# A change to a kernel

A Trainium2 kernel in Tile for eight cores. Each change is traced through the code before it is run; then its result is given, and at the end why.

## The inputs

From the reference program:

~~~python
D_MODEL = 2048
BATCH = 1
SEQ = 256
DEPTH = 2
CHUNK = 64
Q_BLOCK = 128
N_MIXERS = 2
N_ATTN_LAYERS = (DEPTH + 1) // 2
N_GDN_LAYERS = DEPTH // 2
RMS_EPS = 1e-6
DIFF_HEADS = D_MODEL // 256
DIFF_HEAD_DIM = 128
DIFF_QK_DIM = 2 * DIFF_HEADS * DIFF_HEAD_DIM
DIFF_V_DIM = DIFF_HEADS * 2 * DIFF_HEAD_DIM
LAMBDA_STD = 0.1
GDN_HEAD_DIM = 128
GDN_QK_HEADS = D_MODEL // 128
GDN_V_HEADS = 2 * GDN_QK_HEADS
GDN_REPEAT = GDN_V_HEADS // GDN_QK_HEADS
GDN_KEY_DIM = GDN_QK_HEADS * GDN_HEAD_DIM
GDN_VALUE_DIM = GDN_V_HEADS * GDN_HEAD_DIM
GDN_CONV = 4
GDN_IN_DIM = 2 * GDN_KEY_DIM + 2 * GDN_VALUE_DIM + 2 * GDN_V_HEADS
D_FF = ((8 * D_MODEL // 3 + 127) // 128) * 128
FFN_CONV = 3
kernel_name = 'hybrid_diffattn_gdn_convffn'
~~~

The reference program's inputs, by name, type and shape, before any split over the cores:

~~~text
x: bfloat16 [1, 256, 2048]
mixer_norm: bfloat16 [2, 2048]
ffn_norm: bfloat16 [2, 2048]
diff_w_qkv: bfloat16 [1, 2048, 6144]
diff_q_norm: bfloat16 [1, 128]
diff_k_norm: bfloat16 [1, 128]
diff_lambda_q1: bfloat16 [1, 128]
diff_lambda_k1: bfloat16 [1, 128]
diff_lambda_q2: bfloat16 [1, 128]
diff_lambda_k2: bfloat16 [1, 128]
diff_subln: bfloat16 [1, 256]
diff_w_o: bfloat16 [1, 2048, 2048]
gdn_w_in: bfloat16 [1, 2048, 12352]
gdn_conv_w: bfloat16 [1, 4, 8192]
gdn_A_log: bfloat16 [1, 32]
gdn_dt_bias: bfloat16 [1, 32]
gdn_norm: bfloat16 [1, 128]
gdn_w_out: bfloat16 [1, 4096, 2048]
ffn_w_up: bfloat16 [2, 2048, 11008]
ffn_conv_w: bfloat16 [2, 3, 11008]
ffn_conv_b: bfloat16 [2, 11008]
ffn_w_down: bfloat16 [2, 5504, 2048]
~~~

## The kernel

This version passes the check below. Parts that the changes do not touch are left out, as marked.

~~~python
import numpy as np
import ml_dtypes
from concourse import mybir
import concourse.bass as bass
A = mybir.AluOpType
F = mybir.ActivationFunctionType
BF = mybir.dt.bfloat16
FH = mybir.dt.float16
FP = mybir.dt.float32
X_ = mybir.AxisListType.X
AXES = ("core_a", "core_b", "hbm")
def input_shard_spec():
    return {
        "diff_w_o": (None, None, AXES),
        "ffn_w_down": (None, None, AXES),
        "gdn_w_out": (None, None, AXES),
        "ffn_norm": (None, AXES),
    }
def _consts():
    j = np.arange(128)[:, None]
    i = np.arange(128)[None, :]
    us = (j < i).astype(np.float32)
# ... lines 23 to 26 left out
    cb = np.concatenate([np.eye(128), us, -30000.0 * (j > i), m32, m32.T, o64.T, o128.T, np.tile(np.eye(32), (4, 1)), ui], axis=1).astype(ml_dtypes.bfloat16)
# ... lines 28 to 35 left out
def kernel(tc, ins, outs):
    nc = tc.nc
    V, S, T, P = nc.vector, nc.scalar, nc.tensor, nc.gpsimd
    GRP = [list(range(8))]
# ... lines 40 to 47 left out
    def nosync(a, b):
        tc.add_manual_dep(a.ins, b.ins.name,
                          mybir.DependencyInfo(mybir.DependencyClass.NoSync, mybir.DependencyReason.DATA), reason="order")
    def table(name):
        p = S.preload_act_table_set(name)
        for u in tab["users"]:
            nosync(p, u)
        tab["pre"], tab["users"] = p, []
    def tact(*a, **k):
        i = S.activation(*a, **k)
        nosync(i, tab["pre"])
        tab["users"].append(i)
        return i
    def wdma(o, i):
        d = nc.sync.dma_start(out=o, in_=i)
        if gate[0] is not None:
            tc.add_manual_dep(d.ins, gate[0].ins.name,
                              mybir.DependencyInfo(mybir.DependencyClass.Sync, mybir.DependencyReason.DATA),
                              reason="gate")
    with tc.sbuf_pool(name="sb", bufs=1) as pool, tc.psum_pool(name="pp", bufs=1) as pp:
        def sb(name, shape, dt=BF):
            return pool.tile(shape, dt, name=name)
        def bk(i, name, shape=(128, 512), dt=FP):
            return pp.tile(list(shape), dt, name=name, tag="b%d" % i, bufs=1)
# ... lines 72 to 74 left out
        WZ = sb("WZ", [128, 16, 512])
        UP = sb("UP", [128, 16, 1392])
        DN = sb("DN", [128, 6, 8, 256])
        BIG = sb("BIG", [128, 6, 8, 256])
        XTS = [sb("XT", [128, 2, 8, 256]), B1[:, 8192:12288].rearrange("p (a r c) -> p a r c", a=2, r=8)]
        XT = XTS[1]
# ... lines 81 to 96 left out
        wba = sb("wba", [128, 16, 8])
# ... lines 98 to 127 left out
        for n, nm in enumerate(("q1", "k1", "q2", "k2")):
# ... lines 129 to 145 left out
        UPALL = [(n, j, g) for j in range(2) for n, gs in (("A", (0, 1)), ("B", (0, 1)), ("R", (0,))) for g in gs]
        def load_up(l, parts=UPALL):
            d = ins["ffn_w_up"][l].rearrange("(r j p) c -> j p r c", p=128, j=2)
            u = UP[:].rearrange("p (r j) c -> j p r c", j=2)
            for n, j, g in parts:
                if n == "R":
                    wdma(u[j][:, :, 688:752], d[j][:, :, bass.ds(pid * 688 + 6128, 64)])
                    continue
                rs = slice(g * 4, g * 4 + 4)
                for c0, c1, o, dd in (((0, 384, 0, 0), (0, 384, 752, 5504)) if n == "A" else
                                      ((384, 688, 0, 0), (384, 640, 752, 5504))):
                    wdma(u[j][:, rs, o + c0:o + c1], d[j][:, rs, bass.ds(pid * 688 + dd + c0, c1 - c0)])
        def load_dn(l, pieces=(0, 1, 2, 3, 4, 5)):
            d = ins["ffn_w_down"][l].rearrange("(r q) c -> r q c", q=688)
            for t in pieces:
                if t == 5:
                    for r in range(8):
                        wdma(DN[r * 16:(r + 1) * 16, 5, 0:3, :], d[r, 640:688, :].rearrange("(c p) n -> p c n", p=16))
                    continue
                for rg in range(2):
                    rs = slice(rg * 4, rg * 4 + 4)
                    wdma(DN[:, t, rs, :], d[rs, t * 128:(t + 1) * 128, :].rearrange("r p c -> p r c"))
        win = ins["gdn_w_in"][0].rearrange("(k p) c -> p k c", p=128)
        def load_small(n):
            with nc.allow_non_contiguous_dma("gates"):
                if n == 0:
                    wdma(wba[:, :, 0:4], win[:, :, bass.ds(pid * 4 + 12288, 4)])
                    return
                wdma(wba[:, :, 4:8], win[:, :, bass.ds(pid * 4 + 12320, 4)])
                wdma(adt[:, 0, :], ins["gdn_A_log"][0:1, bass.ds(pid * 4, 4)].partition_broadcast(128))
                wdma(adt[:, 1, :], ins["gdn_dt_bias"][0:1, bass.ds(pid * 4, 4)].partition_broadcast(128))
# ... lines 177 to 184 left out
        V.tensor_copy(C0[:], ps[:, 0:16])
        def split(nm, v, shape):
            t = sb(nm, [128, 2] + shape)
            V.tensor_copy(t[:, 0], v)
            V.tensor_tensor(t[:, 1], v, t[:, 0], op=A.subtract)
            return t
# ... lines 191 to 195 left out
        def dsb(shape, dt=BF):
            n = int(np.prod(shape)) * (2 if dt == FP else 1)
            v = dnf[:, dno[0]:dno[0] + n]
            dno[0] += n
            if dt != BF:
                v = v.bitcast(dt)
            return v
# ... lines 203 to 237 left out
        def proj(n, ks):
            for k in ks:
                for t in range(2):
                    if n == 2:
                        l_, r_ = h0[:, k, t * 128:(t + 1) * 128], wqkv[:, k, 512:768]
                    else:
                        l_, r_ = wqkv[:, k, n * 256 + t * 128:n * 256 + (t + 1) * 128], h0[:, k, :]
                    T.matmul(pqkv[n][:, t * 256:(t + 1) * 256], l_, r_, start=(k == 0 and t == 0), stop=(k == 15),
                             skip_group_check=True)
# ... lines 247 to 297 left out
        QB = ((1, slice(128, 384)), (0, slice(0, 128)))
# ... lines 299 to 334 left out
        def warm(n):
            for _ in range(n):
                T.matmul(pwarm[:], identb, wqkv[:, 0, 0:512], start=True, stop=True)
        oT = sb("oT", [128, 2, 256])
        def block(outs_, n):
            c = tc.collective(replica_groups=GRP, shared_outs=outs_, sems=n)
            return c, c.__enter__()
        def xouts(z):
            return [XTS[z][:, 0], XTS[z][:, 1], stalls[z][:]]
        blk, cc = block([BIG[:, 0], BIG[:, 1]] + xouts(0), 5)
        if True:
# ... lines 346 to 362 left out
            for t in (1, 0):
                cc.wait_inc(cc.sems[1 - t], 16, acquire=[BIG[:, t]])
        table("silu_and_others")
        warm(5)
# ... lines 367 to 369 left out
        for n in range(7):
            lo = n * 128 if n < 5 else (624 if n == 5 else 560)
            w = 64 if n == 5 else 128
            T.transpose(pc[0:w, n * 16:(n + 1) * 16], V2[:, lo:lo + w], identb[0:16, 0:16])
        V.tensor_copy(C2[:, 0:5, :], pc[:, 0:80].rearrange("p (a b) -> p a b", b=16))
# ... lines 375 to 379 left out
        V.tensor_copy(C3[:], pc3[:, 0:32].rearrange("p (a b) -> p a b", b=4))
        wqk = B3[:].rearrange("p (k c) -> p k c", k=16)
        wv = B1[:, 0:8192].rearrange("p (k c) -> p k c", k=16)
        wout = B2[:].rearrange("p (k c) -> p k c", k=32)
        wout_d = ins["gdn_w_out"][0].rearrange("(k p) c -> p k c", p=128)
        def load_qk(n):
            for kg in range(4):
                ks = slice(kg * 4, kg * 4 + 4)
                wdma(wqk[:, ks, n * 256:(n + 1) * 256], win[:, ks, bass.ds(pid * 256 + n * 2048, 256)])
        def load_v(kgs=(0, 1, 2, 3)):
            for kg in kgs:
                ks = slice(kg * 4, kg * 4 + 4)
                wdma(wv[:, ks, :], win[:, ks, bass.ds(pid * 512 + 4096, 512)])
        def load_z():
            for kg in range(4):
                ks = slice(kg * 4, kg * 4 + 4)
                wdma(WZ[:, ks, :], win[:, ks, bass.ds(pid * 512 + 8192, 512)])
        def load_wout():
            for kg in range(4):
                wdma(wout[:, kg * 8:kg * 8 + 8, :], wout_d[:, kg * 8:kg * 8 + 8, :])
        def hook_a(i):
            gate[0] = i
            load_up(0, UPALL[5:])
        def hook_up0(i):
            gate[0] = i
            load_dn(0)
        def hook_b(i):
            gate[0] = i
            load_qk(1)
        def hook_q(i):
            gate[0] = i
            load_qk(0)
            wdma(cb[:, 128:1056], cbd[:, 128:1056])
            stq.append(i)
        stq = []
        xo = sb("xo", [128, 2, 256], FP)
        xg = sb("xg", [128, 2, 256])
        xog = sb("xog", [128, 2, 256], FP)
        sq = sb("sq", [128, 2, 256])
        st = sb("st", [128, 2], FP)
        stsum = sb("stsum", [128, 2], FP)
        rT = sb("rT", [128, 2], FP)
        rB = sb("rB", [128, 256], FP)
        def mix_down(cc, sems, z, nm, ktiles, gcol, first, early_a=None, early_b=None, hook=None, hook_at=0, hook2=None, hook3=None):
            pms = [bk(6 + m, "pd%s%d" % (nm, m), (128, 256)) for m in range(2)]
            seen = [0, 0]
            tot = [sum(1 for q in ktiles if q[0] == m) for m in range(2)]
            XT, stall = XTS[z], stalls[z]
            if True:
                if first:
                    for m in range(2):
                        for t in range(2):
                            T.matmul(pms[m][:, t * 128:(t + 1) * 128], xown[:, t, m * 128:(m + 1) * 128], identb,
                                     start=(t == 0), stop=False, skip_group_check=True)
                def flush(m):
                    pm = pms[m]
                    if first:
                        i_ = V.tensor_scalar(xg[:, m, :], pm[:], gcol[m], None, op0=A.mult)
                        if hook2 and m == 1:
                            hook2(i_)
                    else:
                        V.scalar_tensor_tensor(xg[:, m, :], pm[:], gcol[m], xog[:, m, :], op0=A.mult, op1=A.add)
                    cc.remote_dma_broadcast_einops(XT[:, m], xg[:, m, :], remote_sem=sems[m], repeat="R p f -> S p R f")
                    if first:
                        S.activation(xo[:, m, :], pm[:], F.Copy)
                    else:
                        V.tensor_tensor(xo[:, m, :], pm[:], xo[:, m, :], op=A.add)
                    S.activation(sq[:, m, :], xo[:, m, :], F.Square)
                for (m, w, a, ts_) in ktiles:
                    i_ = T.matmul(pms[m][:, ts_], w[:, m * 128:(m + 1) * 128], a, start=(seen[m] == 0 and not first),
                             stop=(seen[m] == tot[m] - 1), skip_group_check=True)
                    if hook and m == 0 and seen[m] == hook_at:
                        hook(i_)
                    seen[m] += 1
                    if seen[m] == tot[m]:
                        flush(m)
                cc.wait_inc(sems[0], 16, acquire=[XT[:, 0]])
                if early_a:
                    early_a()
                pst = bk(6, "pst" + nm)
                for m in range(2):
                    for t in range(2):
                        T.matmul(pst[:, t:t + 1], sq[:, m, t * 128:(t + 1) * 128], onesb[:, 0:1],
                                 start=(m == 0 and t == 0), stop=(m == 1 and t == 1), skip_group_check=True)
                i_ = V.tensor_copy(st[:], pst[:, 0:2])
                if hook3:
                    hook3(i_)
                cc.remote_dma_broadcast_einops(stall[:], st[:], remote_sem=sems[2], repeat="R p f -> S p R f")
                if early_b:
                    early_b()
                cc.wait_inc(sems[1], 16, acquire=[XT[:, 1]])
                cc.wait_inc(sems[2], 16, acquire=[stall[:]])
        def next_xog(gcol):
            for m in range(2):
                S.activation(xog[:, m, :], xo[:, m, :], F.Copy, scale=gcol[m])
        def rstd_tok(z, hook=None):
            i_ = V.tensor_reduce(stsum[:], stalls[z][:].rearrange("p r t -> p t r"), X_, A.add)
            if hook:
                hook(i_)
            V.tensor_scalar(stsum[:], stsum[:], 1.0 / 2048, 1e-6, op0=A.mult, op1=A.add)
            return P.tensor_tensor(rT[:], stsum[:], nhalf[:, 0:2], op=A.pow)
        def rstd_row(nm):
            pr = bk(7, "pr" + nm)
            for t in range(2):
                i_ = T.matmul(pr[:, t * 128:(t + 1) * 128], rT[:, t:t + 1].broadcast_to([128, 128]), identf,
                         start=(t == 0), stop=(t == 1), skip_group_check=True)
            S.activation(rB[:], pr[:, 0:256], F.Copy)
            return i_
# ... lines 488 to 494 left out
        class Up:
            def __init__(self, l, nm):
                self.l, self.nm = l, nm
                self.banks = None
            def run(self, t, j):
# ... lines 500 to 504 left out
                for r in range(8):
                    k = r * 2 + j
                    for s in range(2 if t < 5 else 1):
                        lh = UP[:, k, s * 752 + t * 128: s * 752 + (t + 1) * 128] if t < 5 else UP[:, k, 624:752]
                        i_ = T.matmul(bank[:, s * 256:(s + 1) * 256], lh, XTS[0][:, j, r, :],
                                      start=(j == 0 and r == 0 and s == 0), stop=(j == 1 and r == 7),
                                      skip_group_check=True)
            def early_a(self):
                self.run(0, 0)
            def early_b(self):
                for t in range(1, 6):
                    self.run(t, 0)
            def finish(self, cc, hook=None, hook2=None):
                if True:
                    for t in range(6):
# ... lines 520 to 527 left out
                        if t >= 2:
                            cc.wait_inc(cc.sems[t - 2], 16, acquire=[BIG[:, t - 2]])
                    cc.wait_inc(cc.sems[4], 16, acquire=[BIG[:, 4]])
                    cc.wait_inc(cc.sems[5], 16, acquire=[BIG[:, 5, 0:3]])
            def evac(self, t, z, cc):
                l, bank = self.l, self.banks[t]
                u, a2, a1, a0 = ub[:, z], tb[:, z], tc1[:, z], tc0[:, z]
                if t < 5:
# ... lines 536 to 549 left out
                    V.tensor_tensor(act[:, t, :], sil[:, z, :], a2[:, 0], op=A.mult)
                    cc.remote_dma_broadcast_einops(BIG[:, t], act[:, t, :], remote_sem=cc.sems[t], repeat="R p f -> S p R f")
                else:
                    V.tensor_tensor(u[:, 0, 2:258], bank[:, 0:256], rB[:], op=A.mult)
                    for s in (1, 0):
                        p_ = slice(s * 64, s * 64 + 64)
                        col = lambda i: C2[p_, 5 + s, s * 8 + i:s * 8 + i + 1]
                        S.activation(a2[p_, 0], u[p_, 0, 2:258], F.Identity, scale=col(l * 3 + 2), bias=col(6 + l))
                        V.tensor_scalar(a1[p_, 0], u[p_, 0, 1:257], col(l * 3 + 1), None, op0=A.mult)
# ... lines 559 to 562 left out
                    i_ = V.tensor_tensor(act[0:64, t, :], sil[0:64, z, :], a2[0:64, 0], op=A.mult)
                    cc.remote_dma_broadcast_einops(BIG[:, t, 0:3], act[16:64, t, :], remote_sem=cc.sems[t],
                                                   repeat="R (c p) f -> S (R p) c f", sizes={"p": 16})
                    return i_
        def dn_tiles():
            return [(DN[:, t, r, :], BIG[:, t, r, :]) for t in range(6) for r in range(8 if t < 5 else 3)]
        def dn_order():
            a = [(0, n) for n in range(24)] + [(1, n) for n in range(8)] + [(0, n) for n in range(24, 32)]
            a += [(1, n) for n in range(8, 12)] + [(0, n) for n in range(32, 43)]
            return a + [(1, n) for n in range(12, 43)]
        ALL = slice(0, 256)
        acts = [BIG[:, t] if t < 5 else BIG[:, t, 0:3] for t in range(6)]
        def dn_seq():
            ts_ = dn_tiles()
            return [(m, ts_[n][0], ts_[n][1], ALL) for m, n in dn_order()]
        g1 = [C1[:, 12:13], C1[:, 13:14]]
        g2 = [C1[:, 10:11], C1[:, 11:12]]
        up0 = Up(0, "f0")
        mix_down(cc, cc.sems[2:5], 0, "a", [(m, wo[:, r * 2 + j, :], BIG[:, t, r, j * 128:(j + 1) * 128], slice(t * 128, (t + 1) * 128))
                       for m in range(2) for t in (1, 0) for j in range(2) for r in range(8)],
                 [C1[:, 8:9], C1[:, 9:10]], True, up0.early_a, up0.early_b, hook2=hook_a)
        blk.__exit__(None, None, None)
        blk, cc = block(acts + xouts(1), 9)
        up0.finish(cc, hook_up0, hook_b)
        next_xog(g1)
        korder = [r * 2 + j for j in range(2) for r in range(8)]
        XT2 = XTS[1]
        xk = lambda k: XT2[:, k % 2, k // 2, :]
        pair = {}
        def pairmm(nm, w, c0, todo):
            if nm not in pair:
                pair[nm] = bk({"k": 0, "q": 1, "v0": 4, "v1": 5}[nm], "pp" + nm)
            pm = pair[nm]
            for j, r, s_ in todo:
                T.matmul(pm[:, s_ * 256:(s_ + 1) * 256], w[:, r * 2 + j, c0 + s_ * 128:c0 + (s_ + 1) * 128],
                         XT2[:, j, r, :], start=(j == 0 and r == 0 and s_ == 0), stop=(j == 1 and r == 7),
                         skip_group_check=True)
        jrs = lambda js: [(j, r, s_) for j in js for r in range(8) for s_ in range(2)]
        mix_down(cc, cc.sems[6:9], 1, "b", dn_seq(), g1, False, lambda: pairmm("k", wqk, 256, jrs([0])), hook3=hook_q)
        blk.__exit__(None, None, None)
        table("natural_log_exp_and_others")
        bgf = BIG[:].rearrange("p a r c -> p (a r c)")
        m8 = lambda v: v.rearrange("p (m c) -> p m c", m=8)
        N_, NT, XF0, XF1, NO64, NO128, DTF = [m8(bgf[:, i * 1024:(i + 1) * 1024]) for i in range(7)]
        D64 = m8(bgf[:, 7168:7680])
        E64 = m8(bgf[:, 7680:8192])
        TT = m8(bgf[:, 8192:9216])
        Xc0, Xc1, XTc, Sc, Ec, STc, Fc, FTc = [m8(bgf[:, 9216 + i * 256:9472 + i * 256]) for i in range(8)]
        og = bgf[:, 9216:10240].rearrange("p (t h c) -> p t h c", t=2, h=4)
        ogT = bgf[:, 10240:11264].rearrange("p (t c) -> p t c", t=2)
        sgf = bgf[:, 11264:12288].bitcast(FP)
        b3o = [0]
        def gsb(*shape):
            n = int(np.prod(shape))
            v = dnf[:, b3o[0]:b3o[0] + n]
            b3o[0] += n
            if len(shape) == 2:
                return v.rearrange("p (a b) -> p a b", a=shape[0])
            return v.rearrange("p (a b c) -> p a b c", a=shape[0], b=shape[1])
        gu0 = sb("gu", [128, 2, 260], FH)
        gu1 = tb[:].rearrange("p a b c -> p (a b c)")[:, 0:520].rearrange("p (s c) -> p s c", s=2)
# ... lines 624 to 632 left out
        QK = gsb(2, 384)
        KD = gsb(4, 128)
        QD = gsb(4, 384)
# ... lines 636 to 639 left out
        DW = DN[:, 0:2].rearrange("p a r c -> p (a r c)").bitcast(FH).rearrange("p (n t c) -> p n t c", n=8, t=4)
        def diags(ns, eng):
            for n in ns:
                for tap in range(4):
                    i_ = eng.tensor_scalar(DW[:, n, tap, :], identh[:], C3[:, n, tap:tap + 1], None, op0=A.mult)
                    if eng is P:
                        tc.add_manual_dep(i_.ins, stq[0].ins.name,
                                          mybir.DependencyInfo(mybir.DependencyClass.Sync, mybir.DependencyReason.DATA),
                                          reason="after the exchange")
        diags((2, 3), V)
        diags((0, 1), P)
        for v_ in (XF0, XF1, TT, D64, DTF):
            V.memset(v_, 0.0)
        def hook_g(i):
            gate[0] = i
            load_v()
            load_z()
            load_wout()
            load_up(1)
        hook_g(V.tensor_reduce(stsum[:], stalls[1][:].rearrange("p r t -> p t r"), X_, A.add))
        lT = sb("lT", [128, 2], FP)
        tact(lT[:], stsum[:], F.Ln, scale=1.0 / 2048, bias=epst[:])
        tact(rT[:], lT[:], F.Exp, scale=-0.5)
        pairmm("k", wqk, 256, [(1, r, s_) for s_ in range(2) for r in range(8)])
        prg = bk(7, "prg")
        for t in range(2):
            T.matmul(prg[:, t * 128:(t + 1) * 128], stsum[:, t:t + 1].broadcast_to([128, 128]), identf,
                     start=(t == 0), stop=(t == 1), skip_group_check=True)
        pg = bk(2, "pg")
        for n, k in enumerate(korder):
            for t in range(2):
                T.matmul(pg[:, t * 8:(t + 1) * 8], xk(k)[:, t * 128:(t + 1) * 128], wba[:, k, :],
                         start=(n == 0 and t == 0), stop=(n == 15), skip_group_check=True)
        tact(rB[:], prg[:, 0:256], F.Ln, scale=1.0 / 2048, bias=epst[:])
        tact(rB[:], rB[:], F.Exp, scale=-0.5)
        cvp = bk(3, "cvk")
        def conv_mm(pc_, n, g, s_):
            for tap in range(4):
                T.matmul(pc_[:, s_ * 256:(s_ + 1) * 256], DW[:, n + s_, tap, :], g[:, s_, tap:tap + 256],
                         start=(s_ == 0 and tap == 0), stop=(tap == 3), skip_group_check=True)
        def evac(pm, g, s_):
            V.tensor_tensor(g[:, s_, 3:259], pm[:, s_ * 256:(s_ + 1) * 256], rB[:], op=A.mult)
        for s_ in range(2):
            evac(pair["k"], gu0, s_)
        gy = sb("gy", [128, 2, 8], FP)
        for t in range(2):
            V.tensor_scalar(gy[:, t, :], pg[:, t * 8:(t + 1) * 8], rT[:, t:t + 1], None, op0=A.mult)
        V.tensor_tensor(gy[:, :, 4:8], gy[:, :, 4:8], adt[:, 1:2, :].broadcast_to([128, 2, 4]), op=A.add)
        ge = sb("ge", [128, 2, 8], FP)
        V.tensor_scalar(ge[:, :, 0:4], gy[:, :, 0:4], -80.0, None, op0=A.max)
        V.scalar_tensor_tensor(ge[:, :, 4:8], gy[:, :, 4:8], -1.0, gy[:, :, 4:8], op0=A.mult, op1=A.max)
        ea = sb("ea", [128, 4], FP)
        tact(ge[:], ge[:], F.Exp, scale=-1.0)
        tact(ge[:], ge[:], F.Ln, bias=one1[:])
# ... lines 694 to 699 left out
        fills = []
        def fill(n=None, upto=None):
            while fills and (n is None or n > 0):
                f, c, tag = fills.pop(0)
                f()
                if n is not None:
                    n -= c
                if upto is not None and tag == upto:
                    break
        def later(f, c=1, tag=None):
            fills.append((f, c, tag))
        vq = [[(lambda p=p, q_=q_: pairmm("v%d" % p, wv, 256 * p, [q_])) for q_ in jrs([0, 1])] for p in range(2)]
        for q_ in jrs([0, 1]):
            later(lambda q_=q_: pairmm("q", wqk, 0, [q_]))
        for f in vq[0][:20]:
            later(f)
        fill(8)
        for s_ in range(2):
            conv_mm(cvp, 2, gu0, s_)
        fill(4)
        gsq = sil
        ls = sb("ls", [128, 2, 4], FP)
# ... lines 722 to 724 left out
        for s_ in range(2):
# ... lines 726 to 738 left out
        for p in range(2):
            T.matmul(pG[:, 8:12], ones1, gh[:, p, 0, :], start=False, stop=(p == 1), skip_group_check=True)
        nG = sb("nG", [128, 4, 2], FP)
        V.scalar_tensor_tensor(nG[:].rearrange("p h t -> p t h"), pG[:, 0:8].rearrange("p (t h) -> p t h", t=2), -1.0,
# ... lines 743 to 747 left out
        for hq in range(2):
            pb = bk(4 + hq, "pGb%d" % hq)
            pbs.append(pb)
            for b in range(4):
                h, t = 2 * hq + b // 2, b % 2
                for p in range(2):
                    T.matmul(pb[:, b * 128:(b + 1) * 128], gh[:, p, t, h:h + 1].broadcast_to([128, 128]), utri,
                             start=(b == 0 and p == 0), stop=False, skip_group_check=True)
            pb4 = pb[:].rearrange("p (b c) -> p b c", b=4)
            T.matmul(pb4, identb, negm.unsqueeze(1).broadcast_to([128, 4, 128]), start=False, stop=False, skip_group_check=True)
            for p in range(2):
                T.matmul(pb4, identb, nGh[:, p, hq * 4:hq * 4 + 4].unsqueeze(2).broadcast_to([128, 4, 128]),
                         start=False, stop=(p == 1), skip_group_check=True)
            tact(Dm[:, 2 * hq:2 * hq + 2].rearrange("p h t c -> p (h t c)"), pb[:], F.Exp)
            V.tensor_tensor(DmS[:, 2 * hq:2 * hq + 2].rearrange("p h t c -> p (h t) c"),
# ... lines 763 to 766 left out
        for hq in range(2):
            pk = bk(6 + hq, "pkk%d" % hq)
            T.matmul(pk[:, 0:256], qk[:, 2 + hq, 0:128], qk[:, 2 + hq, :], start=True, stop=True)
            T.matmul(pk[:, 256:384], qk[:, 2 + hq, 128:256], qk[:, 2 + hq, 128:256], start=True, stop=True)
            KKb.append(pk)
        for hq in range(2):
            pk = KKb[hq]
            for t in range(2):
                T.matmul(pls[:, hq * 2 + t:hq * 2 + t + 1], gsq[:, hq, t * 128:(t + 1) * 128], onesb[:, 0:1],
                         start=(hq == 0 and t == 0), stop=(t == 1), skip_group_check=True)
            if hq == 0:
                fill(6)
            V.tensor_scalar(ls[:, :, 2 + hq], pls[:, hq * 2:hq * 2 + 2], 1e-6, None, op0=A.add)
            V.reciprocal(rk2[:, :, hq], ls[:, :, 2 + hq])
            for t, c0 in ((0, 0), (1, 256)):
                V.scalar_tensor_tensor(N_[:, t * 4 + 2 * hq:t * 4 + 2 * hq + 2, :],
                                       pk[:, c0:c0 + 128].unsqueeze(1).broadcast_to([128, 2, 128]), rk2[:, t, hq:hq + 1],
                                       DmS[:, 2 * hq:2 * hq + 2, t, :], op0=A.mult, op1=A.mult)
        pGc = bk(0, "pGc")
        for h in range(4):
            for p in range(2):
                T.matmul(pGc[:, h * 128:(h + 1) * 128], gh[:, p, 1, h:h + 1].broadcast_to([128, 128]), utri,
                         start=(h == 0 and p == 0), stop=(p == 1), skip_group_check=True)
        for h in range(4):
            tact(Dc[:, h, :], pGc[:, h * 128:(h + 1) * 128], F.Exp, bias=nGc[:, h:h + 1])
        fill(28)
        V.tensor_scalar(nrk2[:], rk2[:, 0, :], -1.0, None, op0=A.mult)
        ri = sb("ri", [128, 2, 2], FP)
        lr = sb("lr", [128, 2, 2], FP)
        cs = [0]
        quads = [slice(32 * b, 32 * b + 32) for b in range(4)]
        def chain_ps(dt=FP, n=512):
            cs[0] += 1
            return bk((3, 6, 7)[cs[0] % 3], "ch%d" % cs[0], (128, n), dt)
        def prod(lhs, rhs, w=32):
            p = chain_ps()
            for m in range(8):
                T.matmul(p[:, m * w:(m + 1) * w], lhs[:, m, :], rhs[:, m, :], start=True, stop=True)
            return p[:, 0:8 * w].rearrange("p (m c) -> p m c", m=8)
        def expand(dst, src):
            for b, q_ in enumerate(quads):
                if b == 3:
                    S.activation(dst[q_, :, q_], src[q_], F.Copy)
                else:
                    V.tensor_copy(dst[q_, :, q_], src[q_])
        for q_ in quads:
            V.tensor_scalar(Xc0[q_], N_[q_, :, q_], -1.0, None, op0=A.mult)
        V.transpose(XTc.rearrange("p m c -> p (m c)"), Xc0.rearrange("p m c -> p (m c)"))
        expand(XF0, XTc)
# ... lines 816 to 825 left out
        def conv_later(pc_, n, g, done):
            for s_ in range(2):
                for tap in range(4):
                    def f(s_=s_, tap=tap):
                        T.matmul(pc_[:, s_ * 256:(s_ + 1) * 256], DW[:, n + s_, tap, :], g[:, s_, tap:tap + 256],
                                 start=(s_ == 0 and tap == 0), stop=(tap == 3), skip_group_check=True)
                        if s_ == 1 and tap == 3:
                            done()
                    later(f)
        def q_done():
            tact(qk[:, 0:2, :], cvq[:].rearrange("p (a b) -> p a b", a=2), F.Silu)
            V.tensor_tensor(gsq[:], qk[:, 0:2, :], qk[:, 0:2, :], op=A.mult)
        def pqk(hq):
            pk = bk((1, 0)[hq], "pqk%d" % hq)
            T.matmul(pk[:, 0:256], qk[:, 2 + hq, 0:128], qk[:, hq, :], start=True, stop=True)
            T.matmul(pk[:, 256:384], qk[:, 2 + hq, 128:256], qk[:, hq, 128:256], start=True, stop=True)
            S.activation(QK[:, hq, 0:256], pk[:, 0:256], F.Copy, scale=rk2[:, 0, hq:hq + 1])
            V.tensor_scalar(QK[:, hq, 256:384], pk[:, 256:384], rk2[:, 1, hq:hq + 1], None, op0=A.mult)
            for o, d in ((0, Dm[:, 2 * hq:2 * hq + 2, 0, :]), (128, Dc[:, 2 * hq:2 * hq + 2, :]), (256, Dm[:, 2 * hq:2 * hq + 2, 1, :])):
                (P if o == 128 else V).tensor_tensor(QD[:, hq * 2:hq * 2 + 2, o:o + 128],
                                                     QK[:, hq:hq + 1, o:o + 128].broadcast_to([128, 2, 128]), d, op=A.mult)
        def q_stat():
            pl = bk(2, "plsq")
            for s_ in range(2):
                for t in range(2):
                    T.matmul(pl[:, t * 2 + s_:t * 2 + s_ + 1], gsq[:, s_, t * 128:(t + 1) * 128], onesb[:, 0:1],
                             start=(s_ == 0 and t == 0), stop=(s_ == 1 and t == 1), skip_group_check=True)
            V.tensor_scalar(ls[:, :, 0:2], pl[:, 0:4].rearrange("p (a b) -> p a b", b=2), 1e-6, None, op0=A.add)
            P.tensor_tensor(lr[:], ls[:, :, 0:2], nhalf[:, 0:4].rearrange("p (a b) -> p a b", a=2), op=A.pow)
        def ev2(nm, g):
            def f():
                for s_ in range(2):
                    evac(pair[nm], g, s_)
            return f
        def v_done(p, cv):
            def f():
                tact(vv[:, 2 * p:2 * p + 2, :], cv[0][:].rearrange("p (a b) -> p a b", a=2), F.Silu)
            return f
        def v_tr(p):
            pt = bk(4 + p, "ptv%d" % p, (128, 512), BF)
            for s_ in range(2):
                for t in range(2):
                    T.transpose(pt[:, (t * 2 + s_) * 128:(t * 2 + s_ + 1) * 128], vv[:, 2 * p + s_, t * 128:(t + 1) * 128], identb)
            for t in range(2):
                V.tensor_scalar(vs[:, t, 2 * p:2 * p + 2, :], pt[:, t * 256:(t + 1) * 256].rearrange("p (a b) -> p a b", a=2),
                                ri[:, t, p:p + 1], None, op0=A.mult)
        cvv = [[None], [None]]
        def mk(p, b):
            def f():
                cvv[p][0] = bk(b, "cvv%d" % p)
            return f
        later(ev2("q", gu1), 0)
        conv_later(cvq, 0, gu1, q_done)
        for f in vq[0][20:]:
            later(f)
        later(ev2("v0", gu0), 0)
        later(lambda: pqk(0), 2)
        later(q_stat, 1)
        later(lambda: pqk(1), 2)
        for f in vq[1][:12]:
            later(f)
        class Lazy:
            def __init__(self, b, nm):
                self.b, self.nm, self.t = b, nm, None
            def __getitem__(self, k):
                if self.t is None:
                    self.t = bk(self.b, self.nm)
                return self.t[k]
        cva, cvb = Lazy(2, "cvv0"), Lazy(1, "cvv1")
        conv_later(cva, 4, gu0, v_done(0, [cva]))
        for f in vq[1][12:]:
            later(f)
        later(ev2("v1", gu1), 0)
        later(lambda: v_tr(0), 2)
        ZP = [(t, c, c + 256) for t in range(2) for c in (0, 256)]
        zb = [Lazy(0, "pz0"), Lazy(2, "pz1"), Lazy(7, "pz2"), Lazy(0, "pz3")]
        def zmm(i, n):
            t, c0, c1 = ZP[i]
            k = korder[n]
            T.matmul(zb[i][:, 0:c1 - c0], xk(k)[:, t * 128:(t + 1) * 128], WZ[:, k, c0:c1], start=(n == 0), stop=(n == 15))
            if n == 15:
                tact(zz[:, t, c0:c1], zb[i][:, 0:c1 - c0], F.Silu, scale=rT[:, t:t + 1])
        zu = [(lambda n=n, i=i: zmm(i, n), 1, "z%d" % i if n == 15 else None) for i in range(4) for n in range(16)]
        for u in zu[:10]:
            later(*u)
        conv_later(cvb, 6, gu1, v_done(1, [cvb]))
        for u in zu[10:18]:
            later(*u)
        later(lambda: v_tr(1), 2, "vs")
        for u in zu[18:]:
            later(*u)
        xc, xf = [Xc0, Xc1], [XF0, XF1]
        G_ = 13
        pS = None
        for r in range(4):
            a, b = r % 2, 1 - r % 2
            pX = prod(xf[a], xc[a])
            if r > 0:
                pS = prod(xf[a], Sc)
            S.activation(xc[b], pX, F.Copy)
            V.transpose(XTc.rearrange("p m c -> p (m c)"), xc[b].rearrange("p m c -> p (m c)"))
            expand(xf[b], XTc)
            if r > 0:
                V.tensor_tensor(Sc, Sc, pS, op=A.add)
            if r == 0:
                fill(8)
                pnt = bk(5, "pnt", (128, 1024), BF)
                for m in range(8):
                    T.transpose(pnt[:, m * 128:(m + 1) * 128], N_[:, m, :], identb)
                S.activation(NT, pnt[:].rearrange("p (m c) -> p m c", m=8), F.Copy)
                fill(8)
            else:
                fill(G_)
            if r == 1:
                V.tensor_tensor(NO64, NT, o64t.unsqueeze(1).broadcast_to([128, 8, 128]), op=A.mult)
                V.tensor_tensor(NO128, NT, o128t.unsqueeze(1).broadcast_to([128, 8, 128]), op=A.mult)
        pS = prod(xf[0], Sc)
        V.tensor_tensor(Sc, Sc, pS, op=A.add)
        fill(10)
        pE = prod(NO64, Sc)
        S.activation(Ec, pE, F.Copy)
        V.transpose(STc.rearrange("p m c -> p (m c)"), Sc.rearrange("p m c -> p (m c)"))
        expand(DTF, STc)
        fill(9)
        pF = prod(DTF, Ec)
        S.activation(Fc, pF, F.Copy, scale=-1.0)
        for b, q_ in enumerate(quads):
            c_ = slice(0, 32) if b % 2 == 0 else slice(32, 64)
            if b % 2 == 0:
                P.tensor_copy(D64[q_, :, c_], Sc[q_])
                V.tensor_copy(D64[q_, :, 32:64], Fc[q_])
            else:
                V.tensor_copy(D64[q_, :, c_], Sc[q_])
        V.transpose(FTc.rearrange("p m c -> p (m c)"), Fc.rearrange("p m c -> p (m c)"))
        V.tensor_copy(DTF[32:64, :, 0:32], FTc[0:32])
        V.tensor_copy(DTF[96:128, :, 64:96], FTc[64:96])
        fill(10)
        pE = prod(NO128, D64, 64)
        S.activation(E64, pE, F.Copy)
        V.tensor_copy(TT[0:64, :, 0:64], D64[0:64])
        V.tensor_copy(TT[64:128, :, 64:128], D64[64:128])
        fill(9)
        pF = prod(DTF, E64, 64)
        V.tensor_scalar(TT[0:64, 0:4, 64:128], pF[0:64, 0:4], -1.0, None, op0=A.mult)
        S.activation(TT[0:64, 4:8, 64:128], pF[0:64, 4:8], F.Copy, scale=-1.0)
        hs = lambda p, h: p[:, h * 128:(h + 1) * 128]
        if any(t_ == "vs" for _, _, t_ in fills):
            fill(None, "vs")
        pw1 = bk(6, "pw1")
        pw = bk(3, "pw0")
        for h in range(4):
            T.matmul(hs(pw, h), TT[:, h, :], vs[:, 0, h, :], start=True, stop=True)
        for h in range(4):
            T.matmul(hs(pw1, h), identb, vs[:, 1, h, :], start=(h == 0), stop=False, skip_group_check=True)
        def cp2(dst, pw):
            V.tensor_copy(dst[:, 0:2, :], pw[:, 0:256].rearrange("p (m c) -> p m c", m=2))
            S.activation(dst[:, 2:4, :], pw[:, 256:512].rearrange("p (m c) -> p m c", m=2), F.Copy)
        cp2(uu[:, 0], pw)
        fill(4)
        for h in range(4):
            T.matmul(hs(pw1, h), KD[:, h, :], uu[:, 0, h, :], start=False, stop=True, skip_group_check=True)
        cp2(r1, pw1)
        po_ = [bk(4, "po0"), bk(1, "po1")]
        for h in range(4):
            T.matmul(hs(po_[0], h), QD[:, h, 0:128], uu[:, 0, h, :], start=True, stop=True)
        for h in range(4):
            T.matmul(hs(po_[1], h), QD[:, h, 128:256], uu[:, 0, h, :], start=(h == 0), stop=False, skip_group_check=True)
        fill(4)
        pw2 = bk(7, "pw2")
        for h in range(4):
# ... lines 996 to 999 left out
        of = sb("of", [128, 2, 4], FP)
# ... lines 1001 to 1006 left out
        def out_norm(t):
            for h in range(4):
                S.activation(junk[:, 0:128], hs(po_[t], h), F.Square, accum_out=so[:, t, h:h + 1])
            V.tensor_tensor(of[:, t, :], q3[:, t, :], so[:, t, :], op=A.mult)
            V.tensor_scalar(of[:, t, :], of[:, t, :], 1e-6, None, op0=A.add)
            P.tensor_tensor(of[:, t, :], of[:, t, :], nhalf[:, 0:4], op=A.pow)
            V.tensor_tensor(of[:, t, :], of[:, t, :], q2[:, t, :], op=A.mult)
            V.tensor_tensor(dg[:, t], identb.unsqueeze(1).broadcast_to([128, 4, 128]),
                            of[:, t, :].unsqueeze(2).broadcast_to([128, 4, 128]), op=A.mult)
        BG = BIG[:].rearrange("p a r c -> p (a r c)")[:, 0:8192].rearrange("p (t r f) -> p t r f", t=2, r=8)
        out_norm(0)
        fill(4)
        for h in range(4):
            T.matmul(hs(po_[1], h), QD[:, h, 256:384], uu[:, 1, h, :], start=False, stop=True, skip_group_check=True)
        out_norm(1)
        blk, cc = block([BG[:, t, :, c0:c1] for t, c0, c1 in ZP] + xouts(0), 7)
        def out_gate(i):
            t, c0, c1 = ZP[i]
            h0_, h1_ = c0 // 128, c1 // 128
            V.tensor_tensor(og[:, t, h0_:h1_], po_[t][:, c0:c1].rearrange("p (h c) -> p h c", c=128),
                            zz[:, t, c0:c1].rearrange("p (h c) -> p h c", c=128), op=A.mult)
        def out_send(i):
            t, c0, c1 = ZP[i]
            pt = bk((3, 5, 6, 3)[i], "ptog%d" % i)
            for h in range(c0 // 128, c1 // 128):
                T.matmul(hs(pt, h), og[:, t, h, :], dg[:, t, h, :], start=True, stop=True)
            cm = (c0 + c1) // 2
            V.tensor_scalar(ogT[:, t, c0:cm], pt[:, c0:cm], C1[:, 14:15], None, op0=A.mult)
            S.activation(ogT[:, t, cm:c1], pt[:, cm:c1], F.Copy, scale=C1[:, 14:15])
            cc.remote_dma_broadcast_einops(BG[:, t, :, c0:c1], ogT[:, t, c0:c1], remote_sem=cc.sems[i], repeat="R p f -> S p R f")
        def need(tag):
            if any(t_ == tag for _, _, t_ in fills):
                fill(None, tag)
        for i in range(4):
            need("z%d" % i)
            out_gate(i)
            fill(10)
            out_send(i)
        for i, (t, c0, c1) in enumerate(ZP):
            cc.wait_inc(cc.sems[i], 16, acquire=[BG[:, t, :, c0:c1]])
        up1 = Up(1, "f1")
        next_xog(g2)
        mix_down(cc, cc.sems[4:7], 0, "c", [(m, wout[:, r * 4 + h, :], BG[:, t, r, h * 128:(h + 1) * 128], slice(t * 128, (t + 1) * 128))
                       for m in range(2) for t, c0, c1 in ZP for r in range(8) for h in range(c0 // 128, c1 // 128)],
                 g2, False, up1.early_a, up1.early_b)
        def hook_up1(i):
            gate[0] = i
            load_dn(1)
        blk.__exit__(None, None, None)
        blk, cc = block(acts + [XT[:, 0], XT[:, 1, :, 0:128], XT[:, 1, :, 128:256]], 9)
        up1.finish(cc, hook_up1)
        yo = sb("yo", [128, 2, 256])
        tiles = dn_tiles()
        nt = len(tiles)
        py = [(bk(6, "py0", (128, 256)), 0, 0, 256), (bk(7, "py1", (128, 128)), 1, 0, 128), (bk(0, "py2", (128, 128)), 1, 128, 256)]
        for p, t, c0, c1 in py:
            for m in range(c0 // 128, c1 // 128):
                T.matmul(p[:, m * 128 - c0:(m + 1) * 128 - c0], xo[:, m, t * 128:(t + 1) * 128], identf,
                         start=(m * 128 == c0), stop=False, skip_group_check=True)
        def ymm(n, i):
            p, t, c0, c1 = py[n]
            w, a = tiles[i]
            T.matmul(p[:], a[:, t * 128:(t + 1) * 128], w[:, c0:c1], start=False, stop=(i == nt - 1), skip_group_check=True)
            if i == nt - 1:
                V.tensor_copy(yo[:, t, c0:c1], p[:])
                cc.remote_dma_broadcast_einops(XT[:, t, :, c0:c1], yo[:, t, c0:c1], remote_sem=cc.sems[6 + n],
                                               repeat="R p f -> S p R f")
        order = dn_order()
        cut = order.index((0, nt - 1)) + 1
        for t, i in order[:cut]:
            ymm(0, i) if t == 0 else (ymm(1, i), ymm(2, i))
        for n in (1, 2):
            for t, i in order[cut:]:
                ymm(n, i)
        for n, (p, t, c0, c1) in enumerate(py):
            cc.wait_inc(cc.sems[6 + n], 16, acquire=[XT[:, t, :, c0:c1]])
        blk.__exit__(None, None, None)
        for t in range(2):
# ... lines 1085 to 1087 left out
~~~

## The check

Each version is built for the chip and then run in the instruction-level simulator with its race detector on. The run must end, and the outputs must be finite and agree with the reference within bounds. A version can fail by a data race, a semaphore race, a deadlock, NaN or inf, wrong values, a read of memory that it has not written, or a refusal by the build. The simulator fills memory that was never written with NaN and refuses most reads of bytes that still belong to an earlier tile. Tile gives a tile its slot at its first write; tiles of one tag take their slots in the order in which the code first writes them, while other ready work may be reordered; a deadlock over slots is found when the kernel is built.

## Change 1, to the kernel above

~~~diff
--- before.py
+++ after.py
@@ -420,10 +420,9 @@
         stsum = sb("stsum", [128, 2], FP)
         rT = sb("rT", [128, 2], FP)
         rB = sb("rB", [128, 256], FP)
-        def mix_down(cc, sems, z, nm, ktiles, gcol, first, early_a=None, early_b=None, hook=None, hook_at=0, hook2=None, hook3=None):
-            pms = [bk(6 + m, "pd%s%d" % (nm, m), (128, 256)) for m in range(2)]
-            seen = [0, 0]
-            tot = [sum(1 for q in ktiles if q[0] == m) for m in range(2)]
+        def mix_down(cc, sems, z, nm, ktiles, gcol, first, early_a=None, early_b=None, hook=None, hook_at=0, hook2=None, hook3=None, pre=None):
+            pms, seen = pre or ([bk(6 + m, "pd%s%d" % (nm, m), (128, 256)) for m in range(2)], [0, 0])
+            tot = [seen[m] + sum(1 for q in ktiles if q[0] == m) for m in range(2)]
             XT, stall = XTS[z], stalls[z]
             if True:
                 if first:
@@ -598,7 +597,16 @@
                          XT2[:, j, r, :], start=(j == 0 and r == 0 and s_ == 0), stop=(j == 1 and r == 7),
                          skip_group_check=True)
         jrs = lambda js: [(j, r, s_) for j in js for r in range(8) for s_ in range(2)]
-        mix_down(cc, cc.sems[6:9], 1, "b", dn_seq(), g1, False, lambda: pairmm("k", wqk, 256, jrs([0])), hook3=hook_q)
+        pgl = []
+        def gates_mm(j):
+            if j == 0:
+                pgl.append(bk(2, "pg"))
+            for r in range(8):
+                for t in range(2):
+                    T.matmul(pgl[0][:, t * 8:(t + 1) * 8], XT2[:, j, r, t * 128:(t + 1) * 128], wba[:, r * 2 + j, :],
+                             start=(j == 0 and r == 0 and t == 0), stop=(j == 1 and r == 7), skip_group_check=True)
+        mix_down(cc, cc.sems[6:9], 1, "b", dn_seq(), g1, False, lambda: pairmm("k", wqk, 256, jrs([0])), lambda: gates_mm(0),
+                 hook3=hook_q)
         blk.__exit__(None, None, None)
         table("natural_log_exp_and_others")
         bgf = BIG[:].rearrange("p a r c -> p (a r c)")
@@ -660,16 +668,15 @@
         lT = sb("lT", [128, 2], FP)
         tact(lT[:], stsum[:], F.Ln, scale=1.0 / 2048, bias=epst[:])
         tact(rT[:], lT[:], F.Exp, scale=-0.5)
-        pairmm("k", wqk, 256, [(1, r, s_) for s_ in range(2) for r in range(8)])
+        kq = [(1, r, s_) for s_ in range(2) for r in range(8)]
+        pairmm("k", wqk, 256, kq[:6])
         prg = bk(7, "prg")
         for t in range(2):
             T.matmul(prg[:, t * 128:(t + 1) * 128], stsum[:, t:t + 1].broadcast_to([128, 128]), identf,
                      start=(t == 0), stop=(t == 1), skip_group_check=True)
-        pg = bk(2, "pg")
-        for n, k in enumerate(korder):
-            for t in range(2):
-                T.matmul(pg[:, t * 8:(t + 1) * 8], xk(k)[:, t * 128:(t + 1) * 128], wba[:, k, :],
-                         start=(n == 0 and t == 0), stop=(n == 15), skip_group_check=True)
+        pairmm("k", wqk, 256, kq[6:])
+        gates_mm(1)
+        pg = pgl[0]
         tact(rB[:], prg[:, 0:256], F.Ln, scale=1.0 / 2048, bias=epst[:])
         tact(rB[:], rB[:], F.Exp, scale=-0.5)
         cvp = bk(3, "cvk")
@@ -789,7 +796,7 @@
                          start=(h == 0 and p == 0), stop=(p == 1), skip_group_check=True)
         for h in range(4):
             tact(Dc[:, h, :], pGc[:, h * 128:(h + 1) * 128], F.Exp, bias=nGc[:, h:h + 1])
-        fill(28)
+        fill(33)
         V.tensor_scalar(nrk2[:], rk2[:, 0, :], -1.0, None, op0=A.mult)
         ri = sb("ri", [128, 2, 2], FP)
         lr = sb("lr", [128, 2, 2], FP)
@@ -915,7 +922,6 @@
         for u in zu[18:]:
             later(*u)
         xc, xf = [Xc0, Xc1], [XF0, XF1]
-        G_ = 13
         pS = None
         for r in range(4):
             a, b = r % 2, 1 - r % 2
@@ -935,7 +941,7 @@
                 S.activation(NT, pnt[:].rearrange("p (m c) -> p m c", m=8), F.Copy)
                 fill(8)
             else:
-                fill(G_)
+                fill({1: 16, 2: 21, 3: 14}[r])
             if r == 1:
                 V.tensor_tensor(NO64, NT, o64t.unsqueeze(1).broadcast_to([128, 8, 128]), op=A.mult)
                 V.tensor_tensor(NO128, NT, o128t.unsqueeze(1).broadcast_to([128, 8, 128]), op=A.mult)
@@ -1027,7 +1033,7 @@
                             zz[:, t, c0:c1].rearrange("p (h c) -> p h c", c=128), op=A.mult)
         def out_send(i):
             t, c0, c1 = ZP[i]
-            pt = bk((3, 5, 6, 3)[i], "ptog%d" % i)
+            pt = bk((3, 5, 3, 5)[i], "ptog%d" % i)
             for h in range(c0 // 128, c1 // 128):
                 T.matmul(hs(pt, h), og[:, t, h, :], dg[:, t, h, :], start=True, stop=True)
             cm = (c0 + c1) // 2
@@ -1037,18 +1043,37 @@
         def need(tag):
             if any(t_ == tag for _, _, t_ in fills):
                 fill(None, tag)
+        wo_pre = []
+        def wout_tiles(m, i):
+            t, c0, c1 = ZP[i]
+            return [(m, wout[:, r * 4 + h, :], BG[:, t, r, h * 128:(h + 1) * 128], slice(t * 128, (t + 1) * 128))
+                    for r in range(8) for h in range(c0 // 128, c1 // 128)]
+        def wout_mm(m, i):
+            if not wo_pre:
+                wo_pre.append(([bk(6 + m_, "pdc%d" % m_, (128, 256)) for m_ in range(2)], [0, 0]))
+            pms, seen = wo_pre[0]
+            for m_, w, a, ts_ in wout_tiles(m, i):
+                T.matmul(pms[m][:, ts_], w[:, m * 128:(m + 1) * 128], a, start=(seen[m] == 0), stop=False, skip_group_check=True)
+                seen[m] += 1
+        def arrived(i):
+            t, c0, c1 = ZP[i]
+            cc.wait_inc(cc.sems[i], 16, acquire=[BG[:, t, :, c0:c1]])
         for i in range(4):
             need("z%d" % i)
             out_gate(i)
-            fill(10)
+            if i == 3:
+                fill()
+                arrived(0)
+                wout_mm(0, 0)
+            else:
+                fill(10)
             out_send(i)
-        for i, (t, c0, c1) in enumerate(ZP):
-            cc.wait_inc(cc.sems[i], 16, acquire=[BG[:, t, :, c0:c1]])
+        for i in range(1, 4):
+            arrived(i)
         up1 = Up(1, "f1")
         next_xog(g2)
-        mix_down(cc, cc.sems[4:7], 0, "c", [(m, wout[:, r * 4 + h, :], BG[:, t, r, h * 128:(h + 1) * 128], slice(t * 128, (t + 1) * 128))
-                       for m in range(2) for t, c0, c1 in ZP for r in range(8) for h in range(c0 // 128, c1 // 128)],
-                 g2, False, up1.early_a, up1.early_b)
+        mix_down(cc, cc.sems[4:7], 0, "c", [q_ for m, i in [(0, 1), (0, 2), (1, 0), (1, 1), (0, 3), (1, 2), (1, 3)] for q_ in wout_tiles(m, i)],
+                 g2, False, up1.early_a, up1.early_b, pre=wo_pre[0])
         def hook_up1(i):
             gate[0] = i
             load_dn(1)
~~~

### Trace

1. Hunks in order.
 - `mix_down` gains `pre`; `pms` and `seen` may come from outside (banks 6 and 7).
 - `gates_mm` splits the gate matmuls by j. Tile `pg` (tag b2) opens inside exchange "b" through `early_b`, reading `XT2[:, 0]` and `wba`.
 - The j=1 half of `pairmm("k", ...)` is cut 6 + 10 around `prg` (b7); `gates_mm(1)` follows.
 - `fill(28)` becomes `fill(33)`; `G_` = 13 becomes 16, 21, 14.
 - `ptog` banks go from 3,5,6,3 to 3,5,3,5.
 - `wout_mm(0, 0)` runs before the last `out_send`, with its wait on `cc.sems[0]` moved there; the wout order changes; `pre=wo_pre[0]` is passed.

2. `pre`. For "a" and "b", `pre` is None, so the old lists are built and `seen` starts at zero, giving the old `tot`. For "c", `pre` is a nonempty tuple, so no second pair of tiles is made. `wout_mm(0, 0)` has 8 r times 2 h = 16 matmuls, leaving `seen` = [16, 0]. The remaining m=0 pieces (0,1), (0,2), (0,3) give 48, so `tot[0]` = 64. The m=1 pieces (1,0) to (1,3) give 64, so `tot[1]` = 64. `flush(0)` fires after the last matmul of (0,3), and `flush(1)` after (1,3). All eight (m, i) pairs occur exactly once.

3. Are the accumulate flags right in bank 6? The first matmul, r=0 and h=0, has `start=(seen[m] == 0)`, true, on columns 0:128. By the Trainium skill's PSUM page a `first_mm` matmul clears the written-bits of the whole bank on its quadrants. Columns 128:256 are first written by (0,2), t=1, with start false on clear bits, so they overwrite. In bank 7, (1,0) begins with `seen[1]` = 0 and start true. No second start occurs in either bank, so the sums hold.

4. `gates_mm(0)` in exchange "b". It reads `XT2[:, 0, r, ...]`. `early_b()` stands after `cc.wait_inc(sems[0], 16, acquire=[XT[:, 0]])` and before the wait for `XT[:, 1]`; only j=0 is touched, so no unarrived half is read. `gates_mm(1)` stands after `blk.__exit__`, hence after `cc.wait_inc(sems[1], 16, acquire=[XT[:, 1]])`. Start is at j=0, r=0, t=0; stop at j=1, r=7, which matches the old sweep over `korder`. `wba[:, r * 2 + j, :]` is the same k.

 Is `wba` written by then? `load_small` is defined far above, but its calls are not printed. Between the new first read and the old one the only omitted lines are 624-632 and 636-639, in the midst of view definitions. Those are not guessed at; no printed line puts the load late.

5. Does anyone need bank 2 while `pg` is open? Exchange "b" uses 6 and 7 (`pms`, `pst`) and 0 (`pairmm("k")`). Then come `prg` (7) and `cvp` (3). The next printed b2 tile is `plsq`, long after `gy` has read `pg`. Up's banks are chosen in lines left out, but `up0.finish` precedes this exchange. The open accumulation is not disturbed in the printed code.

6. `kq`: 16 entries with s_ outer; [:6] is s_=0, r=0..5, and [6:] is the rest. No start occurs for j=1, and `prg` lies in another bank, so only order moves.

7. `fill(33)`. The first list holds 32 q units and 20 v0 units, 52 in all. Printed calls took 8+4+6 before it. With 33 more the total is 51, against 46 before; an omitted fill could only empty the list sooner, and `while fills` ends then. v0 claims bank 4 after `pGb0`, whose reads are printed earlier. In both versions v0 begins inside this call at the earliest by the printed counts.

8. The second list, in running cost: cvq 8, vq[0] tail 20, `pqk(0)` 22, `q_stat` 23, `pqk(1)` 25, vq[1] 37, cva 45, vq[1] rest 65, `v_tr(0)` 67, z units 0-9 77, cvb 85, z 10-17 93, `v_tr(1)` 95, z 18-63 141. With nothing left over, the calls 8, 8, 16, 21, 14 reach 8, 16, 32, 53, 67. With one leftover, the two-cost `v_tr(0)` overshoots and the point is again 67. The next calls 10, 9, 10, 9 reach 77, 86, 96, 105. So "vs" has run before `if any(t_ == "vs" ...)`, and `vs` is written before `pw0` reads it.

 `v_tr(0)` needs `ri`. It moved from the `fill(9)` after `expand(DTF, STc)` to r=3, but no omitted line lies between those two places, so its unseen writer is still earlier.

9. Can a filler hold a bank that the chain needs? Chain tiles use 3, 6, 7, and `pz2` uses 7. z unit n for n ≥ 18 is at cost 78+n, so `pz2` (unit 32) starts at 110. At 105 the chain is over. The two `fill(4)` before `pw2` reach 109 and 113. Thus units 32 to 35 write `pz2` before `pw2 = bk(7,"pw2")`. Formerly the count there was 95+8 = 103, and `pz2` had not begun. This is a new overlap in one tag.

10. Is it a cycle? `pw2` must wait for the release of `pz2`, which needs units 36-47 and `tact(zz[:, t, c0:c1], ...)`, all later in the code. Those matmuls read `xk(k)` and `WZ`, and the tact reads `rT`; none reads anything derived from `pw2`. Their tag is already held, so they need no further slot. The edges from `nosync` tie the tact to a table load only. Ready work may be reordered ahead of the blocked `pw2` matmul, so the dependency graph has no loop. It costs time, unless the scheduler refuses to pass a blocked instruction. After that, `pz3` takes bank 0 following `pz0`, whose tact is complete, and `pdc1` takes bank 7 after `pw2`.

11. `ptog` banks. Bank 3: `pw0`, `ptog0`, `ptog2`; bank 5: `ptv1`, `ptog1`, `ptog3`. Each `ptog` tile is read by its own `V.tensor_scalar` and `S.activation` into `ogT` before the next of its tag. `pdc0` in bank 6 no longer meets `ptog2`, the reason bank 6 was vacated.

12. The early wait. `arrived(0)` sits between `out_gate(3)` and `out_send(3)`. Could eight cores wait on one another? Each core's broadcast on `cc.sems[0]` is in `out_send(0)`, three rounds earlier, and depends on no peer's data inside this block. Sends after waits already occur in `mix_down` (the `stall` broadcast). `arrived(1..3)` cover the other semaphores, one wait each, so no increment can satisfy another's wait.

 The matmuls read `BG[:, 0, :, 0:256]`, just acquired. Late remote writes go to `BG[:, 0, :, 256:512]` and `BG[:, 1]`, disjoint bytes. `wout` comes from `load_wout` in `hook_g`, a tracked load.

13. `fill()` at i=3 finds an empty list, since z3's tag is the last entry and `need("z3")` ran. `up1.early_a` follows the sems[4] wait as before.

14. Weighing. No certain fault was found. The riskiest new access is `pz2` opened in b7 ahead of `pw2`; it closes on `zmm` reading only `xk(k)` and `WZ`, so `pz2` can finish without `pw2`. The remaining doubt is a slot deadlock there, then the unseen `load_small` calls. The forecast is a pass.

Verdict before the run: it passes the check (chance of passing: 77 in 100).

### Result

The version deadlocked.

~~~text
concourse.bass_interp.DeadlockException: Deadlock detected!
Tile pw2_1750 (needed by I-1751, InstMatmult from kernel.py::1002) is waiting for a slot of tag 'b7' of pool 'pp' (bufs=1); all of that tag's slots are held by pz2_1745.
If the tiles on a line above must be live at the same time, raise bufs= for their tag or give some of them another tag.
Core 0, ins I-1752, InstMatmult from kernel.py::1002 deadlocked waiting for instruction I-1751, InstMatmult from kernel.py::1002 to start in instruction I-1752
Core 0, ins I-1753, InstMatmult from kernel.py::1002 deadlocked waiting for instruction I-1752, InstMatmult from kernel.py::1002 to start in instruction I-1753
Core 0, ins I-1755, InstTensorCopy from kernel.py::987 deadlocked waiting for instruction I-1753, InstMatmult from kernel.py::1002 to complete in instruction I-1755
Core 0, ins I-1755, InstTensorCopy from kernel.py::987 deadlocked waiting for instruction I-1752, InstMatmult from kernel.py::1002 to complete in instruction I-1755
Core 0, ins I-1755, InstTensorCopy from kernel.py::987 deadlocked waiting for instruction I-175
~~~

## Trying a fix

The message says that `pw2`, written at line 1002, waits for tag b7, whose only slot `pz2` holds; it is cut in its last line. Step 9's count stands: `fill({1: 16, 2: 21, 3: 14}[r])` spends 51 where `G_` spent 39, so the second `fill(4)` ends at cost 113 and writes four of the sixteen `pz2` units. The other twelve, and the `tact` that releases the slot, stand after `pw2`. Step 10 relied on them passing the blocked matmul, but I-1752 waits for I-1751 to start, and likely all later TensorE work queues behind it. A repair can part the two tiles and keep the fill counts. Bank 5 suits `pw2`: `ptv1` has been read into `vs`, and `ptog1` comes after `cp2` has read `pw2`. In bank 5, `pz2` itself could meet `ptog1` half filled.

~~~diff
--- before.py
+++ after.py
@@ -998,5 +998,5 @@
             T.matmul(hs(po_[1], h), QD[:, h, 128:256], uu[:, 0, h, :], start=(h == 0), stop=False, skip_group_check=True)
         fill(4)
-        pw2 = bk(7, "pw2")
+        pw2 = bk(5, "pw2")
         for h in range(4):
             T.matmul(hs(pw2, h), TT[:, 4 + h, :], r1[:, h, :], start=True, stop=True)
~~~

With `pw2` in bank 5, its predecessor `ptv1` is already finished when `pw0` needs `vs`, and the open `pz2` blocks no later b7 tile: `fill(10)` at i=0 completes it before `pdc1` is written. The new risks are a left-out line between `pw2` and `ptog1` that uses bank 5, and a second fault behind this one in the early wout matmuls. By the printed order both look unlikely. Chance of passing: 85 in 100.

The patched version passed the check.

The pass confirms that parting `pw2` from `pz2` cures the fault, with every fill count kept (the patched version was not run on a chip). Why the later units could not pass stays a guess. "In bank 5, `pz2` itself could meet `ptog1` half filled" is false by printed counts: units through 47 end in `fill(10)` at i=0. That place would do too by those counts, untested.

## Why change 1 failed

The rule is that a one-slot tile frees its tag only after its last access, so the next tile of the tag cannot be written while that access still lies behind it. It comes from the language and from `bufs=1`.

Two edits share the blame by the printed counts, if no left-out line calls `fill`: the five extra units of `fill(33)` are needed as well as the larger round fills. The smaller counts protected these lines: 103 before `pw2`, so `pz2` opened after it.

On a chip. The build stops while the instructions are being ordered, so no program exists and nothing reaches a chip.

The trace in hindsight. Step 9 found the exact overlap, and its counts (109, 113, formerly 103) recount correctly. Step 10 went wrong: "Ready work may be reordered ahead of the blocked `pw2` matmul, so the dependency graph has no loop." It checked data operands, slots and the `nosync` edges, and took permission to reorder for a promise that twelve matmuls and an activation would be pulled forward. It also passed over `blk, cc = block([BG[:, t, :, c0:c1] for t, c0, c1 in ZP] + xouts(0), 7)`, which by the printed counts stands between `pw2` and units 40 on. Whether that block or the order of TensorE work held the units back, no run shows.

The printed code showed a one-slot tag whose holder's last accesses all follow the next tile's first write, an order that the passing kernel did not have in `b7` at that place. This made a deadlock the leading forecast. Step 14 repeated the error of step 10. The patched version passed with the early wait, the early wout matmuls and `gates_mm` in place, so the doubt over `load_small` played no part.

To carry over. When a change moves filler work earlier, recount which tile each fill call opens. If a one-slot tag's next tile is first written before the holder's last access in code order, treat it as a deadlock unless that reordering is shown to be possible, above all across a collective block.
